# A change to a kernel

A Trainium2 kernel in raw Bass. Each change is traced through the code before it is run; then its result is given, and at the end why.

## The inputs

From the reference program:

~~~python
D_MODEL = 2048
BATCH = 1
SEQ = 256
DEPTH = 1
MEM_LEN = 256
A_HEADS = 6
A_HEAD_DIM = 128
A_KV_RANK = 256
IDX_HEADS = 16
IDX_DIM = 64
TOPK_MAX = 256
Q_BLOCK = 128
B_HEADS = 12
B_KV_HEADS = 2
B_HEAD_DIM = 64
WINDOW = 128
BAND_BLOCK = 128
C_HEADS = 4
C_HEAD_DIM = 128
NUM_BUCKETS = 32
MAX_DISTANCE = 128
EPS = 1e-6
A_WIDTH = A_HEADS * A_HEAD_DIM
B_WIDTH = B_HEADS * B_HEAD_DIM
B_KV_WIDTH = B_KV_HEADS * B_HEAD_DIM
C_WIDTH = C_HEADS * C_HEAD_DIM
N_BRANCH = 3
IN_SIZES = (A_WIDTH, A_KV_RANK, IDX_HEADS * IDX_DIM, IDX_DIM, IDX_HEADS, A_WIDTH,
            B_WIDTH, B_KV_WIDTH, B_KV_WIDTH, B_WIDTH,
            C_WIDTH, C_WIDTH,
            N_BRANCH * D_MODEL)
IN_COLS = sum(IN_SIZES)
N_META = 16
POOL_WIDTH = D_MODEL // 2
POOL_WINDOWS = (2, 4, 8, 16)
N_POOL_GROUPS = len(POOL_WINDOWS)
POOL_GROUP_DIM = POOL_WIDTH // N_POOL_GROUPS
CONV_WIDTH = D_MODEL // 2
CONV_KERNEL = 31
D_FF = 4 * D_MODEL
IN_COLS_2 = POOL_WIDTH + 2 * CONV_WIDTH + 2 * D_MODEL
def setup_inputs(seed=0):
    out = dict(first_inputs(seed))
    for name, value in second_inputs(seed + 1).items():
        if name != "x":
            out[name + "_2"] = value
    return out
def setup_inputs(seed=0):
    import zlib
    import numpy as np
    out = dict(_drawn_inputs(seed))
    spreads = {}
    factors = {'norm_g': 2.907,
     'kv_norm_g': 8.0,
     'idx_k_ln_g': 4.277,
     'idx_k_ln_b': 7.786,
     'q_norm_a': 8.0,
     'k_norm_a': 8.0,
     'q_norm_b': 8.0,
     'k_norm_b': 8.0,
     'sinks_b': 200.0,
     'mem_norm_g': 8.0,
     'q_norm_c': 8.0,
     'k_norm_c': 8.0,
     'gate_bias': 8.0,
     'b_dw_2': 200.0,
     'conv_ln_b_2': 200.0,
     'meta_2': 6.211,
     'g_pre_mix_2': 8.0,
     'pool_scale_2': 8.0,
     'conv_ln_g_2': 64.0,
     'g_post_mix_2': 8.0,
     'g_pre_mlp_2': 8.0,
     'g_post_mlp_2': 8.0}
    for name, (base, spread) in spreads.items():
        noise = np.random.default_rng([zlib.crc32(name.encode()), seed]).standard_normal(out[name].shape)
        drawn = base * np.exp(spread * noise) if base else spread * noise
        out[name] = __import__('jax').numpy.asarray(drawn.astype(out[name].dtype))
    for name, factor in factors.items():
        out[name] = (out[name] * factor).astype(out[name].dtype)
    return out
~~~

## The kernel

This version passes the check below. Parts that the changes do not touch are left out, as marked.

~~~python
import math
from contextlib import ExitStack
import numpy as np
import concourse.bass as bass
from concourse import mybir
F32 = mybir.dt.float32
F32R = mybir.dt.float32r
ALU = mybir.AluOpType
ACT = mybir.ActivationFunctionType
AX = mybir.AxisListType.X
P = 128
D = 2048
KT = D // P
T = 256
META = 16
# ... lines 16 to 30 left out
ROW = 512
SLAB = 4
STAGES = 8
COPIES = 16
PAIRS = 4
# ... lines 36 to 63 left out
class Chain:
    def __init__(self, eng, sem):
        self.eng, self.sem, self.n, self.term = eng, sem, 0, 0
    def __call__(self, ins):
        ins.then_inc(self.sem, 1)
        self.n += 1
        self.eng.wait_ge(self.sem, self.n + self.term)
    def put(self, ins):
        ins.then_inc(self.sem, 1)
        self.n += 1
def repeat(eng, count, unroll, body, chain=None, links=0):
# ... lines 75 to 94 left out
    def __init__(self, steps, parts, unroll, by_tile=0, in_turns=0):
        self.steps, self.parts, self.unroll, self.by_tile = steps, parts, unroll, by_tile
# ... lines 97 to 100 left out
        self.S = len(self.pieces)
    def place(self, slab0, group0):
        self.slab0, self.group0 = slab0, group0
# ... lines 104 to 111 left out
def build(nc, A, out):
    ctx = ExitStack()
    with ctx:
        ctx.enter_context(nc.sbuf_tensor("arena", [P, 53200], F32))
        BASE = 16512
        def at(name, kb, shape, dt=F32):
            return nc.alloc_sbuf_tensor_at(name, shape, dt, offset=BASE + int(kb * KB))
        def sem(name):
            return ctx.enter_context(nc.semaphore(name))
# ... lines 121 to 123 left out
        stage_rows = at("stage_rows", 0, [P, STAGES, 2, ROW])
        high_rows = at("high_rows", 32, [P, PAIRS, 2, ROW], F32R)
        low_rows = at("low_rows", 48, [P, PAIRS, 2, ROW], F32R)
# ... lines 127 to 136 left out
        Z = 85
# ... lines 138 to 176 left out
        x_rows = at("x_rows", Z + 106, [P, 2, D])
        meta_in = at("meta_in", Z + 68, [META, D])
        meta_t = at("meta_t", Z + 76, [P, KT, META])
# ... lines 180 to 196 left out
        mix_gain = at("mix_gain", Z + 32, [P, D])
        gain_rows = at("gain_rows", Z + 40, [P, D])
# ... lines 199 to 204 left out
        aux = ctx.enter_context(nc.psum_tensor("aux", [P, 4, 512], F32))
# ... lines 206 to 212 left out
        sinks = small[:, 56:68]
# ... lines 214 to 223 left out
        landed = [sem(f"landed{s}") for s in range(STAGES)]
        issued, high_done, split_done, used, acc_free = sem("issued"), sem("high_done"), sem("split_done"), sem("used"), sem("acc_free")
        act_link, dve_link, pool_link = sem("act_link"), sem("dve_link"), sem("pool_link")
        S = {}
        def s(name):
            if name not in S:
                S[name] = sem(name)
            return S[name]
        starts = bucket_starts()
        A = {n: (v[0] if v.shape[0] == 1 else v) for n, v in A.items()}
# ... lines 234 to 303 left out
        jobs = {}
# ... lines 305 to 313 left out
        for w, b, slabs, before in (("w_up_a", 0, 3, 0), ("w_up_c", 2, 2, 3), ("w_up_b", 1, 3, 5)):
# ... lines 315 to 329 left out
        for q in range(4):
# ... lines 331 to 335 left out
            order.append((f"w_down{q}", Job(4, [Part(A["w_down_2"], 0, [2] * 8, None, ("f_ready", 8 * q), cols=ROW, stride=ROW, row0=q * KT, rows=f_pair)], 2, LAST if q == 3 else 0)))
        slab0 = group0 = 0
        for name, job in order:
            slab0, group0 = job.place(slab0, group0)
# ... lines 340 to 351 stand in the diff
            sp.dma_start((stage_rows if p.by_rows else stage)[:, slot, 0:kt, 0:p.cols], src.rearrange("(k p) n -> p k n", p=P)).then_inc(landed[slot], 16)
        def round_high(act, job, i, u, idx):
            n, n_static = job.slab(i, u, idx)
            p, _, k, kt, _ = job.pieces[idx]
            slot, pr = n_static % STAGES, n_static % PAIRS
            act.wait_ge(landed[slot], 16 * (n_static // STAGES + 1) + i * (16 * (job.unroll * job.S // STAGES)))
            if job is jobs["w_up_first"] and idx < 3:
                act.activation(first_high[:, idx], stage_rows[:, slot], ACT.Copy).then_inc(high_done, 1)
                return
# ... lines 361 to 366 stand in the diff
            slot, pr = n_static % STAGES, n_static % PAIRS
# ... lines 368 to 373 stand in the diff
                              high[:, pr, 0:kt, 0:p.cols].bitcast(F32), ALU.subtract).then_inc(split_done, 1)
        def stream(eng, split, name, body=None, chain=None, links=0, beside=None, lead=None, hold=0, at_once=False):
            job = jobs[name]
            tail = -(-PAIRS // job.S)
            def step(i, u, known):
                for idx, (_, part, _, _, last) in enumerate(job.pieces):
                    ahead = u * job.S + idx + PAIRS
                    at = (i * job.unroll + u) * job.S + idx if lead or hold else 0
# ... lines 382 to 385 left out
                    if hold and at >= job.steps * job.S - hold:
                        pass
                    elif known:
                        n = job.slab0 + i * job.unroll * job.S + ahead
                        if n < len(stream_of_slabs):
                            j2, s2, idx2 = stream_of_slabs[n]
                            split(eng, j2, s2 // j2.unroll, s2 % j2.unroll, idx2)
                    else:
                        split(eng, job, i, ahead // job.S, ahead % job.S)
                    if last and body and not at_once:
                        body(i, u, part)
                    if beside:
                        beside((i * job.unroll + u) * job.S + idx)
            count = job.steps - tail
            looped = 0 if beside or count // job.unroll < 2 else count // job.unroll * job.unroll
# ... lines 401 to 404 left out
        def by_tile(pe, job, i, u, between):
            pieces = list(enumerate(job.pieces))[-job.by_tile:]
            for t in range(2):
                for idx, (p, part, k0, kt, _) in pieces:
                    n, n_static = job.slab(i, u, idx)
                    pr = n_static % PAIRS
                    _, bank, _ = job.group(i, u, part)
                    if t == 0:
# ... lines 413 to 415 left out
                        pe.wait_ge(split_done, STAGES + n + 1)
# ... lines 417 to 430 left out
        def first_by_tile(pe, job, between):
            g, bank, _ = job.group(0, 0, 0)
            pe.wait_ge(acc_free, g + 1)
            for t in range(2):
                for idx in range(4):
                    n, n_static = job.slab(0, 0, idx)
                    p, _, k0, kt, _ = job.pieces[idx]
                    if t == 0:
                        pe.wait_ge(split_done, STAGES + n + 1)
# ... lines 440 to 443 left out
                    high_src, low_src = (first_high[:, idx], first_low[:, idx]) if idx < 3 else (high_rows[:, n_static % PAIRS], low_rows[:, n_static % PAIRS])
# ... lines 445 to 452 left out
        def multiply(pe, job, i, u, beside=None, between=None, first_slab=None):
            for idx, (p, part, k0, kt, last) in enumerate(job.pieces):
                if job.by_tile and i * job.unroll + u == job.steps - 1 and idx >= job.S - job.by_tile:
                    if idx == job.S - job.by_tile:
                        by_tile(pe, job, i, u, between)
                    continue
                if job is jobs["w_up_first"] and idx < 4:
                    if idx == 0:
                        first_by_tile(pe, job, between)
                    continue
# ... lines 463 to 466 left out
                pr = n_static % PAIRS
                by_k = first_slab if idx < 2 else None
                if p.ready and not by_k:
                    name, before = p.ready
# ... lines 471 to 476 stand in the diff
                    first, final = k0 + k == 0, last and k == kt - 1
                    high, low = (v[:, pr, k, 0:p.cols] for v in ((high_rows, low_rows) if p.by_rows else (w_high, w_low)))
# ... lines 479 to 484 left out
                for j in range(0 if p.rows else p.cols // P):
                    bk = acc[:, 2 * bank + j, :]
                    def tile(w, k):
                        return w[:, pr, k, j * P:(j + 1) * P]
                    if p.width:
# ... lines 490 to 496 left out
                        continue
# ... lines 498 to 505 left out
                if beside:
                    beside((i * job.unroll + u) * job.S + idx)
        def group_done(eng, job, i, u, part=0):
            g, bank, last = job.group(i, u, part)
            eng.wait_ge(used, PAIRS + last + 1)
# ... lines 511 to 513 left out
        def fold(dve, dst, banks):
            return dve.tensor_reduce(dst, banks.rearrange("p j (h t) -> p j t h", h=2), AX, ALU.add)
        block = ctx.enter_context(nc.Block())
        @block.sync
        def _(sp):
# ... lines 519 to 525 stand in the diff
                if name == "mem_kv":
                    xr = x_of_rows
                    for n in range(job.S):
                        if n == 0:
                            sp.dma_start(mem_t[:, 0, :], A["mem_t"][:, 0, :]).then_inc(s("mem_in0"), 16)
                        if n < 2:
                            for k in range(2):
                                if (n, k) == (0, 1):
                                    sp.dma_start(mem_t[:, 1, :], A["mem_t"][:, 1, :]).then_inc(s("mem_in5"), 16)
                                sp.dma_start(stage_rows[:, n, k, :], A["w_mem_kv"][k * P:(k + 1) * P, n * ROW:(n + 1) * ROW]).then_inc(s(f"first_in{n}") if k == 0 else landed[n], 16)
                            sp.sem_inc(issued, 1)
                        else:
                            load_slab(sp, job, 0, 0, n)
                        for c, lo, hi in MEM_AFTER.get(n, ()):
                            sp.dma_start(mem_t[:, lo:hi, :], A["mem_t"][:, lo:hi, :]).then_inc(s(f"mem_in{c}"), 16)
                        if n in X_AFTER:
                            for c in X_AFTER[n]:
                                cols = slice(c * 512, (c + 1) * 512)
                                sp.dma_start(x_in[:, :, cols], xr[:, cols].rearrange("(t p) d -> p t d", p=P)).then_inc(s("x_in"), 16)
                        if n == 9:
# ... lines 546 to 551 stand in the diff
                t, r = e // 4, e % 4
                sp.wait_ge(s("rows_ready"), e + 1)
                sp.dma_start(out[0, t * P:(t + 1) * P, r * ROW:(r + 1) * ROW], y_rows[:, t, r * ROW:(r + 1) * ROW]).then_inc(s("stored"), 16)
            sp.wait_ge(s("stored"), 16 * 8)
        @block.gpsimd
        def _(pool):
# ... lines 558 to 576 left out
            for r in range(P // COPIES):
                first = r * COPIES
                pool.wait_ge(used, PAIRS + jobs["early"].slab0 + READ_AT + 2 * r)
# ... lines 580 to 588 left out
            for h in range(A_HEADS):
# ... lines 590 to 592 left out
                pool.tensor_tensor(mk[:, 0:P], toep[:, h, P:T], work[:, 0:P], ALU.add).then_inc(s("masked"), 1)
                pool.tensor_tensor(mk[:, P:3 * P], toep[:, h, :], work[:, P:3 * P], ALU.add).then_inc(s("masked"), 1)
# ... lines 595 to 603 left out
            def load_bias(n):
# ... lines 605 to 610 left out
                pool.dma_start(bias_ring[:, n % 2, :], A["gate_bias"][cols].partition_broadcast(P)).then_inc(s(f"bias_in{n % 2}"), 16)
# ... lines 612 to 615 left out
            for n in range(6):
                load_bias(n)
            gated(3, late[:, L_CQ:L_CQ + 4, :], L_CGATE, 4)
# ... lines 619 to 627 stand in the diff
            for g in range(4):
                pool.wait_ge(s("glu_sig"), g + 1)
                v = glu[:, 2 * g:2 * g + 2, TAPS - 1 - META:]
                pool.tensor_tensor(v, v, gate[:, g % 2, :].rearrange("p (a t) -> p a t", a=2), ALU.mult).then_inc(s("glu_done"), 1)
            for q, g in enumerate(POOL_ORDER):
# ... lines 633 to 637 left out
                for r in range(g + 1):
                    dst = window[:, r % 2, :].rearrange("p (a t) -> p a t", a=2)
                    link(pool.tensor_tensor(dst[:, :, 2 * reach - 1:TM], src[:, :, 2 * reach - 1:TM], src[:, :, reach - 1:TM - reach], ALU.add))
                    src = dst
# ... lines 642 to 650 stand in the diff
                pool.wait_ge(s("row_squared"), e + 1)
                pool.tensor_tensor(v, v, gain_rows[:, r * ROW:(r + 1) * ROW], ALU.mult).then_inc(s("y_scaled"), 1)
        @block.scalar
        def _(act):
# ... lines 655 to 666 left out
            def high_unit(pair, gain, q, first):
                act.wait_ge(s("turned_pe"), q + 1)
                for a in range(2):
                    k = 2 * q + a
                    act.activation(pair[:, k, 0, :], aux[:, q % 4, a * T:(a + 1) * T], ACT.Copy, scale=column(gain, k)).then_inc(s("pair_high"), 1)
            def high_mem(k):
                act.activation(mem_pair[:, k, 0, :], mem_t[:, k, :], ACT.Copy, scale=column("mem_norm_g", k)).then_inc(s("pair_high"), 1)
# ... lines 674 to 687 left out
            for n in range(2):
                act.wait_ge(s(f"first_in{n}"), 16)
                act.activation(high_rows[:, n, 0, :], stage_rows[:, n, 0, :], ACT.Copy).then_inc(s("first_high"), 1)
# ... lines 691 to 694 left out
                act.activation(high_rows[:, n, 1, :], stage_rows[:, n, 1, :], ACT.Copy).then_inc(high_done, 1)
# ... lines 696 to 698 left out
            def mem_evacuate(step, dst):
                banks, group = group_done(act, jobs["mem_kv"], 0, 0, step)
                act.wait_ge(acc_free, 2 + group)
                for t in range(2):
                    act.activation(dst[:, t, :], banks[:, t, :], ACT.Copy).then_inc(s("mem_rows"), 1)
                act.wait_ge(s("mem_rows"), 2 * step + 2)
# ... lines 705 to 708 left out
            def beside_mem(n):
# ... lines 710 to 712 left out
                if n == 7:
                    act.wait_ge(s("input_squared"), 1)
# ... lines 715 to 721 stand in the diff
                    for q in (2 * (n - 11), 2 * (n - 11) + 1):
                        high_unit(hT, "norm_g", q, 8)
# ... lines 724 to 734 left out
            def square_steps(name, n):
                i = stages(SQUARE_AT[name], n, 0)
                if i is None:
# ... lines 738 to 771 left out
            def head_steps(name, n):
                unit = stages(TURN_AT[name], n, 0)
                if unit is not None:
# ... lines 775 to 784 left out
                    act.activation(dst, turned_banks[:, 0:w], ACT.Copy).then_inc(s("probs_copied"), len(unit))
                for h in stages(LOGITS_AT[name], n, 1) or ():
# ... lines 787 to 798 left out
                    if kind == "B":
                        for t in range(2):
                            act.activation(esink[:, b, t:t + 1], sinks[:, c:c + 1], ACT.Exp, bias=negmax[:, b, t:t + 1]).then_inc(s("sink_exps"), 1)
            def turned_keys(dst, bank, gain, turned, count, done):
                act.wait_ge(s(turned), count)
                act.activation(dst, aux[:, bank, :].rearrange("p (a t) -> p a t", a=2), ACT.Copy, scale=gain).then_inc(s(done), 1)
            def beside_early(n):
# ... lines 806 to 819 left out
                if n == 17:
                    for a in range(2):
                        act.activation(ckv_pair[:, a, 0, :], early[:, E_CKV + a, :], ACT.Copy, scale=column("kv_norm_g", a)).then_inc(s("ckv_high"), 1)
# ... lines 823 to 825 left out
            def kv_body(i, u, part):
# ... lines 827 to 832 left out
                for t in range(2):
                    act.activation(kv_rows[:, t, r * ROW:(r + 1) * ROW], banks[:, t, :], ACT.Copy, scale=rs_col("ckv", t)).then_inc(s("kv_rows"), 1)
                act.wait_ge(s("kv_rows"), 2 * r + 2)
                act.sem_inc(acc_free, 1)
            def bkv_body(i, u, part):
                banks, group = group_done(act, jobs["bkv"], 0, 0)
                act.wait_ge(acc_free, 2 + group)
                for t in range(2):
                    act.activation(bkv[:, t, :], banks[:, t, 0:2 * P], ACT.Copy).then_inc(s("bkv_rows"), 1)
# ... lines 842 to 848 left out
            def beside_late(name):
                def steps(n):
# ... lines 851 to 868 left out
                    if n == 55:
                        act.wait_ge(s("bk_turned"), 1)
                        act.activation(kT_b[:], aux[:, 1, 0:T], ACT.Copy, scale=k_gain[:, 2:3]).then_inc(s("kb_ready"), 1)
# ... lines 872 to 883 left out
            def silu(name, first, steps, gates, rounds, n):
                r = {0: 0, 1: 1, 4: 2}.get(n, rounds)
                if r < rounds:
                    if r == 0:
                        act.wait_ge(s("gate_used"), steps)
                    silu_step(first + r, gates, r)
            def gate_groups(name, n0, split_before, beside):
                def body(i, u, part):
                    if part == 1:
                        return
                    r = i * jobs[name].unroll + u
# ... lines 895 to 903 left out
            def high_turned(pair, q, bank, turned_sem, done):
                act.wait_ge(s(turned_sem), q + 1)
                act.activation(pair[:, 2 * q:2 * q + 2, 0, :], aux[:, bank, :].rearrange("p (a t) -> p a t", a=2), ACT.Copy).then_inc(s(done), 1)
            def high_scaled(pair, q, bank, first_col, gain, turned_sem, done):
                act.wait_ge(s(turned_sem), q + 1)
                for a in range(2):
                    k = 2 * q + a
                    act.activation(pair[:, k, 0, first_col:first_col + T], aux[:, bank, a * T:(a + 1) * T], ACT.Copy,
                                   scale=column(gain, k)).then_inc(s(done), 1)
            def merged_high(name, n):
                r = MERGED_AT[name].get(n)
                if r is not None:
                    for q in (2 * r, 2 * r + 1):
                        high_turned(merged_pair, q, q % 2, "merged_turned", "merged_high")
            def beside_up_b(n):
# ... lines 919 to 925 stand in the diff
                            act.wait_ge(s("meta_squared"), r)
                        act.activation(rstd[0:META, 0:ROW], meta_in[:, r * ROW:(r + 1) * ROW], ACT.Square,
# ... lines 928 to 934 left out
            def residual_squares(n):
                r = SQUARES_AT.get(n)
                if r is None:
# ... lines 938 to 945 left out
            def residual_high(name, n):
                r = RESIDUAL_AT[name].get(n)
                if r is not None:
# ... lines 949 to 966 left out
            def d_high(name, n):
# ... lines 968 to 972 left out
                act.activation(d_pair[:, 2 * g:2 * g + 2, 0, :], tmp[:, q % 2, 0:2 * T].rearrange("p (a t) -> p a t", a=2), ACT.Copy).then_inc(s("d_high"), 1)
            rounding("glu_in", glu_body, beside_values)
            rounding("pools", beside=lambda n: d_high("pools", n))
            def layer_norm_steps(n):
# ... lines 977 to 986 left out
                if q is not None:
                    act.wait_ge(s("conv_scaled"), q + 1)
                    for k in (2 * q, 2 * q + 1):
                        act.activation(square[:, q % 2, (k % 2) * T:(k % 2 + 1) * T], conv[:, k, :], ACT.Sigmoid,
                                       bias=column("conv_ln_b_2", k), scale=column("conv_ln_g_2", k)).then_inc(s("conv_sig"), 1)
                        act.wait_ge(s("conv_sig"), k + 1)
                        act.activation(conv[:, k, :], conv[:, k, :], ACT.Identity,
                                       bias=column("conv_ln_b_2", k), scale=column("conv_ln_g_2", k)).then_inc(s("conv_affine"), 1)
            def conv_high(q):
# ... lines 996 to 998 left out
                act.activation(conv_pair[:, 2 * q:2 * q + 2, 0, :], conv[:, 2 * q:2 * q + 2, :], ACT.Copy).then_inc(s("conv_high"), 1)
            def sigmoid_rows(dst, banks, done, count):
                for t in range(2):
                    act.activation(dst[t], banks[:, t, :], ACT.Sigmoid, scale=rs_1[:, t:t + 1]).then_inc(s(done), 1)
                act.wait_ge(s(done), count)
                act.sem_inc(acc_free, 1)
            def gate_b_body(i, u, part):
                r = 4 * i + u
                banks, group = group_done(act, jobs["conv_gates"], i, u, part)
                if part == 1:
                    for a in range(2):
                        k = 2 * POOL_ORDER[r] + a
                        act.activation(y_pair[:, k, 0, :], banks[:, a, 0:T], ACT.Copy, scale=column("pool_scale_2", k)).then_inc(s("y_high"), 1)
# ... lines 1012 to 1045 left out
            def high_tile(q, t):
                for a in range(2):
                    k = 2 * q + a
                    act.activation(u2[:, k, 0, t * P:(t + 1) * P], aux[:, q, (2 * a + t) * P:(2 * a + t + 1) * P], ACT.Copy,
                                   scale=column("g_pre_mlp_2", k)).then_inc(s("u2_high"), 1)
# ... lines 1051 to 1112 left out
        def _(pe):
            def products(name, beside=None, between=None, first=None):
                job = jobs[name]
                if beside:
                    for step in range(job.steps):
                        multiply(pe, job, step // job.unroll, step % job.unroll, beside, between, None if step else first)
                    return
                repeat(pe, job.steps, job.unroll, lambda i, u: multiply(pe, job, i, u))
# ... lines 1121 to 1123 left out
            pe.sem_inc(used, PAIRS)
# ... lines 1125 to 1139 left out
            def first_products(n, k):
# ... lines 1141 to 1143 left out
                pe.wait_ge(split_done, STAGES + n + 1)
# ... lines 1145 to 1286 left out
            def beside_late(name):
                def steps(n):
# ... lines 1289 to 1402 left out
                    turn_tile(q, 0)
                    turn_tile(q, 1).then_inc(s("h2_turned"), 1)
            products("w_o_2", lambda n: mix_turn("w_o_2", n), turn_tile0)
# ... lines 1406 to 1412 stand in the diff
            dve.sem_inc(split_done, STAGES)
            dve.sem_inc(acc_free, 2)
            def bias_rows(eighth):
                dve.wait_ge(s("consts"), 3)
                for b in range(eighth * BUCKETS // 8, (eighth + 1) * BUCKETS // 8):
                    lo = T - starts[b + 1]
                    hi = T - starts[b]
                    mm = dve.tensor_scalar(brow[:, lo:hi], zrow[:, lo:hi], relT[:, b:b + 1], None, ALU.add)
# ... lines 1421 to 1423 left out
            def variance_of(r, src, inv_d, eps):
                dve.tensor_scalar(r, src, inv_d, eps, ALU.mult, ALU.add).then_inc(s("chain_var"), 1)
                dve.wait_ge(s("chain_root"), 8)
                link(dve.reciprocal(r, r))
            def chain_var(c, *parts):
                for kind, first, src, inv_d, eps in parts:
                    n = src.shape[-1]
                    link.put(dve.tensor_scalar(rs[:, RS[kind] + first:RS[kind] + first + n], src, inv_d, eps, ALU.mult, ALU.add))
# ... lines 1432 to 1460 left out
            def first_low_rows(n, k, done):
                dve.tensor_tensor(low_rows[:, n, k, :], stage_rows[:, n, k, :], high_rows[:, n, k, :].bitcast(F32), ALU.subtract).then_inc(done, 1)
# ... lines 1463 to 1469 left out
            first_low_rows(0, 1, split_done)
# ... lines 1471 to 1473 left out
            first_low_rows(1, 1, split_done)
# ... lines 1475 to 1479 left out
            def fold_into(name, dst, tile0=0, done=None):
                job = jobs[name]
                def body(i, u, part):
                    banks, group = group_done(dve, job, i, u)
                    g = i * job.unroll + u
# ... lines 1485 to 1490 left out
            def beside_mem(n):
                if n == 7:
                    dve.wait_ge(s("input_squared"), 2)
                    chain_var(0, ("x", 0, own("x", 2), 1.0 / D, EPS))
                    chain_inverse(0)
# ... lines 1496 to 1502 stand in the diff
                    for half in range(2):
                        dve.tensor_scalar(center[:, half * 64:half * 64 + 64], ident[0:64, 0:64], 1.0 / IDX_DIM, None, ALU.subtract).then_inc(s("center"), 1)
# ... lines 1505 to 1508 left out
            def ikw_body(i, u, part):
                banks, group = group_done(dve, jobs["ikw"], i, u)
                dve.wait_ge(acc_free, 2 + group)
                dve.tensor_reduce(ikw[:], banks[:, 0, :].rearrange("p (h t) -> p t h", h=2), AX, ALU.add).then_inc(acc_free, 1)
# ... lines 1513 to 1516 left out
            def index_steps(name, n):
# ... lines 1518 to 1520 left out
                for h in () if first is None else (first, first + 1):
# ... lines 1522 to 1524 left out
                    for t in range(2):
                        lo, hi = head_cols("A", t)
                        dve.scalar_tensor_tensor(out=score[:, lo:hi], in0=lg[:, h % 2, lo:hi], scalar=iw[:, t, h:h + 1], in1=score[:, lo:hi],
                                                 op0=ALU.mult, op1=ALU.add).then_inc(s("idx_added"), 1)
# ... lines 1529 to 1543 left out
            def head_logits(h):
# ... lines 1545 to 1547 left out
                products = aux[:, logits_bank(h), :]
# ... lines 1549 to 1553 left out
                for t in range(2):
                    lo, hi = head_cols(kind, t)
                    if kind == "A":
                        link.put(dve.scalar_tensor_tensor(out=l[:, lo:hi], in0=products[:, lo:hi], scalar=rs_col("aq", t * A_HEADS + c),
                                                          in1=bias_mask[b][:, lo:hi], op0=ALU.mult, op1=ALU.add))
                    elif kind == "B":
                        link.put(dve.scalar_tensor_tensor(out=l[:, lo:hi], in0=products[:, lo:hi], scalar=rs_col("bq", t * B_HEADS + c),
                                                          in1=toep[:, A_HEADS + c, T - (hi - lo):T], op0=ALU.mult, op1=ALU.add))
                if kind != "C":
                    dve.wait_ge(dve_link, link.n)
                for t in range(2):
                    lo, hi = head_cols(kind, t)
                    src = products[:, lo:hi] if kind == "C" else l[:, lo:hi]
                    link.put(dve.tensor_reduce(negmax[:, b, t:t + 1], src, AX, ALU.max))
# ... lines 1568 to 1574 stand in the diff
                    link(dve.scalar_tensor_tensor(out=negmax[:, b, :], in0=negmax[:, b, :], scalar=-1.0, in1=by_token, op0=ALU.mult, op1=ALU.mult))
                else:
                    link(dve.tensor_scalar(negmax[:, b, :], negmax[:, b, :], -1.0, None, ALU.mult))
# ... lines 1578 to 1581 left out
            def scale_probs(unit):
# ... lines 1583 to 1585 left out
                if HEADS[h0][0] == "B":
                    dve.wait_ge(s("sink_exps"), 2 * HEADS[last][1] + 2)
                    link(dve.tensor_tensor(denom[:, b0:b1, :], denom[:, b0:b1, :], esink[:, b0:b1, :], ALU.add))
# ... lines 1589 to 1616 left out
            def beside_early(n):
# ... lines 1618 to 1653 left out
                if n == 7:
                    dve.wait_ge(s("ik_products"), 3)
                    link(dve.scalar_tensor_tensor(out=ikn[:], in0=ikn[:], scalar=column("idx_k_ln_g"), in1=aux[:, 1, 0:T], op0=ALU.mult, op1=ALU.mult))
                    dve.tensor_scalar(ikn[:], ikn[:], column("idx_k_ln_b"), None, ALU.add).then_inc(s("ik_ready"), 1)
# ... lines 1658 to 1672 left out
            def beside_late(name):
                def steps(n):
# ... lines 1675 to 1724 left out
            def gated_product(name, n0, beside):
                job = jobs[name]
                def body(i, u, part):
# ... lines 1728 to 1731 left out
                    if part == 0:
# ... lines 1733 to 1735 left out
                        for t in range(2):
                            dve.tensor_tensor(tmp[:, t, 0:ROW], banks[:, t, :], bias_ring[:, n % 2, :], ALU.add).then_inc(s("gate_in"), 1)
# ... lines 1738 to 1752 left out
                    for t in range(2):
                        dve.tensor_tensor(merged[:, t, cols], merged[:, t, cols], gate[:, t, 0:ROW], ALU.add).then_inc(s("gate_used"), 1)
# ... lines 1755 to 1759 left out
            def merged_low(name, n):
                r = MERGED_AT[name].get(n - 1)
                if r is not None:
                    for q in (2 * r, 2 * r + 1):
                        low_turned(merged_pair, q, q % 2, "merged_high", "merged_ready")
            def beside_up_b(n):
                r = {3: 0, 4: 1, 6: 2}.get(n)
                if r is not None:
# ... lines 1768 to 1774 left out
            def wo_body(i, u, part):
                banks, _ = group_done(dve, jobs["w_o"], i, u)
# ... lines 1777 to 1783 stand in the diff
                dve.sem_inc(acc_free, 1)
            def residual_low(name, n):
                r = RESIDUAL_AT[name].get(n if name == "glu_in" else n - 1)
                if r is not None:
                    for q in (2 * r, 2 * r + 1):
                        low_scaled(uT, q, 2 + q % 2, META, "g_pre_mix_2", "u_high", 0)
# ... lines 1790 to 1796 stand in the diff
                    v = tmp[:, 0, 0:KT * META].rearrange("p (k t) -> p k t", k=KT)
                    link(dve.tensor_tensor(v, meta_t[:],
                                           params[:, g0:g0 + KT].unsqueeze(2).to_broadcast([P, KT, META]), ALU.mult))
# ... lines 1800 to 1802 left out
                if n == 31:
                    dve.wait_ge(s("h1_squared"), 8)
                    link(dve.tensor_reduce(rs_1, sums_1, AX, ALU.add))
                    dve.tensor_scalar(rs_1, rs_1, 1.0 / D, EPS, ALU.mult, ALU.add).then_inc(s("chain_var"), 1)
# ... lines 1807 to 1957 left out
            def conv_out_body(i, u, part):
# ... lines 1959 to 1966 left out
                for t in range(2):
                    dve.tensor_tensor(m[:, t, cols], m[:, t, cols], gate_b[:, t, cols], ALU.add).then_inc(s("m_rows"), 1)
            def mix_low(name, n):
                r = MIXED_AT[name].get(n - 1)
                if r is not None:
# ... lines 1972 to 1976 left out
            def gained(banks, r, t):
                cols = slice(r * ROW, (r + 1) * ROW)
                link.put(dve.tensor_tensor(mixed[:, t, cols], banks[:, t, :], mix_gain[:, cols], ALU.mult))
            def mixed_body(i, u, part):
                r = 2 * i + u
                if r == 3:
# ... lines 1983 to 1989 stand in the diff
                dve.wait_ge(dve_link, link.n)
                dve.sem_inc(acc_free, 1)
            _, last_bank, _ = jobs["w_o_2"].group(1, 1, 0)
            last_banks = acc[:, 2 * last_bank:2 * last_bank + 2, :]
            def add_mixed(r, t):
                v = h_rows[:, t, r * ROW:(r + 1) * ROW]
                dve.scalar_tensor_tensor(out=v, in0=mixed[:, t, r * ROW:(r + 1) * ROW], scalar=rs_2[:, t:t + 1], in1=v,
                                         op0=ALU.mult, op1=ALU.add).then_inc(s("h2_rows"), 1)
# ... lines 1998 to 2005 left out
            def last_mixed(n):
# ... lines 2007 to 2009 left out
                t = {28: 0, 31: 1}.get(n)
                if t is not None:
                    if t == 0:
# ... lines 2013 to 2015 left out
                        link(dve.tensor_reduce(rest_2, sums_2[:, :, 0:3], AX, ALU.add))
                        link(dve.tensor_scalar(rest_2, rest_2, 1.0 / D, EPS, ALU.mult, ALU.add))
                    dve.wait_ge(s("mix_squared"), 7 + t)
                    dve.tensor_scalar(rs_2[:, t:t + 1], sums_2[:, t, 3:4], 1.0 / D, rest_2[:, t:t + 1], ALU.mult, ALU.add).then_inc(s("chain_var"), 1)
# ... lines 2020 to 2054 left out
            def up_body(name, first=0):
                job = jobs[name]
                def body(i, u, part):
                    banks, _ = group_done(dve, job, i, u, part)
                    g = first + i * job.unroll + u + part
# ... lines 2060 to 2069 left out
            def down_body(q):
                job = jobs[f"w_down{q}"]
                def body(i, u, part):
                    r = i * job.unroll + u
# ... lines 2074 to 2077 left out
                    for t in range(2):
# ... lines 2079 to 2081 left out
                        else:
                            dve.tensor_tensor(v, banks[:, t, :], v, ALU.add).then_inc(s("down"), 1)
                    dve.wait_ge(s("down"), 8 * q + 2 * r + 2)
# ... lines 2085 to 2091 stand in the diff
                _, bank, _ = jobs["w_down3"].group(1, 1, 0)
                cols = slice(3 * ROW, 4 * ROW)
                for t in range(2):
# ... lines 2095 to 2099 left out
                    dve.tensor_tensor(v, acc[:, 2 * bank + t, :], v, ALU.add).then_inc(s("down"), 1)
                    dve.wait_ge(s("down"), 24 + 7 + t)
                    link.put(dve.tensor_tensor(tmp[:, t, 0:ROW], v, gain_rows[:, cols], ALU.mult))
                    dve.wait_ge(s("row_squared"), 7 + t)
                    dve.tensor_scalar(out_rs[:, t:t + 1], row_sums[:, t, 3:4], 1.0 / D, out_rest[:, t:t + 1], ALU.mult, ALU.add).then_inc(s("chain_var"), 1)
                    dve.wait_ge(s("chain_root"), 11 + t)
                    link(dve.reciprocal(out_rs[:, t:t + 1], out_rs[:, t:t + 1]))
                    for r in range(4):
# ... lines 2108 to 2110 left out
                        dve.scalar_tensor_tensor(out=v, in0=v if r < 3 else tmp[:, t, 0:ROW], scalar=out_rs[:, t:t + 1],
                                                 in1=h_rows[:, t, r * ROW:(r + 1) * ROW], op0=ALU.mult, op1=ALU.add).then_inc(s("rows_ready"), 1)
            splitting("w_up_first", first_body, beside=beside_first, at_once=True)
            for q in range(4):
                splitting(f"w_up{q}", up_body(f"w_up{q}", 0 if q else 2), 3, beside=None if q else beside_up0)
                splitting(f"w_down{q}", down_body(q))
                if q == 0:
                    dve.wait_ge(s("h2_squared"), 8)
                    link(dve.tensor_reduce(eps_3, sums_3, AX, ALU.add))
# ... lines 2120 to 2148 left out
~~~

## The check

Each version is built for the chip and then run in the instruction-level simulator with its race detector on. The run must end, and the outputs must be finite and agree with the reference within bounds. A version can fail by a data race, a semaphore race, a deadlock, NaN or inf, wrong values, a read of memory that it has not written, or a refusal by the build. The simulator fills memory that was never written with NaN and refuses most reads of bytes that still belong to an earlier tile. The race detector takes semaphore waits and drains, with what follows from them, as order. Queue order serves between TensorE's matmuls and transposes, except in the row-tile case below; on another engine it does not order a compute instruction's write after an earlier compute instruction's read, whatever the distance. It also counts as data races, when nothing orders them, two engines on one PSUM bank and 32-partition quadrant, reads included; two matmuls from different row tiles of one tiling mode into one bank and quadrant; and two Pool instructions in which different Q7 cores both read or both write the same 16 partitions, the cores being counted from each operand's start partition. A wait on an engine's compute instruction covers its earlier compute instructions. Most reads of SBUF or PSUM bytes last written under another tensor's name are refused, padding included.

## Change 1, to the kernel above

~~~diff
--- before.py
+++ after.py
@@ -340,12 +340,24 @@
             jobs[name] = job
         names = [name for name, _ in order]
         stream_of_slabs = [(job, step, idx) for _, job in order for step in range(job.steps) for idx in range(job.S)]
+        ADDED = {}
+        for q in range(3):
+            job = jobs[f"w_down{q}"]
+            for step in range(job.steps - 1):
+                for idx in range(1, job.S, 2):
+                    ADDED[job.slab0 + step * job.S + idx] = len(ADDED)
+        low_added = [sem(f"low_added{b}") for b in range(2)]
+        def wait_added(eng, n):
+            e = ADDED.get(n) if isinstance(n, int) else None
+            if e is not None:
+                eng.wait_ge(low_added[e % 2], 16 * (e // 2 + 1))
         def load_slab(sp, job, i, u, idx):
             step = i * job.unroll + u
             n, n_static = job.slab(i, u, idx)
             p, _, k, kt, _ = job.pieces[idx]
             slot = n_static % STAGES
             sp.wait_ge(split_done, n + 1)
+            wait_added(sp, n - STAGES if isinstance(n, int) else None)
             sp.sem_inc(issued, 1)
             rows = slice((p.row0 + k) * P, (p.row0 + k + kt) * P)
             src = p.w[rows, bass.ds(p.col0 + step * p.stride, p.cols)] if p.stride else p.w[POOL_ORDER[step], :, :]
@@ -361,6 +373,8 @@
             act.wait_ge(used, n + 1)
             src, high = (stage_rows, high_rows) if p.by_rows else (stage, w_high)
             act.activation(high[:, pr, 0:kt, 0:p.cols], src[:, slot, 0:kt, 0:p.cols], ACT.Copy).then_inc(high_done, 1)
+            if isinstance(n, int) and n in ADDED:
+                act.activation(low_rows[:, pr], stage_rows[:, slot], ACT.Copy, scale=-1.0).then_inc(s("low_negated"), 1)
         def subtract_low(dve, job, i, u, idx):
             n, n_static = job.slab(i, u, idx)
             p, _, k, kt, _ = job.pieces[idx]
@@ -368,6 +382,9 @@
             dve.wait_ge(high_done, n + 1)
             if job is jobs["w_up_first"] and idx < 3:
                 dve.tensor_tensor(first_low[:, idx], stage_rows[:, slot], first_high[:, idx].bitcast(F32), ALU.subtract).then_inc(split_done, 1)
+                return
+            if isinstance(n, int) and n in ADDED:
+                dve.sem_inc(split_done, 1)
                 return
             src, high, low = (stage_rows, high_rows, low_rows) if p.by_rows else (stage, w_high, w_low)
             dve.tensor_tensor(low[:, pr, 0:kt, 0:p.cols], src[:, slot, 0:kt, 0:p.cols],
@@ -471,6 +488,7 @@
                     pe.wait_ge(s(name), before + ((0 if p.stride else 2 * u) + k0 + kt + 1) // 2)
                 if not by_k:
                     pe.wait_ge(split_done, STAGES + n + 1)
+                    wait_added(pe, n)
                 for k in range(kt if p.rows else 0):
                     if by_k:
                         by_k(idx, k)
@@ -519,7 +537,7 @@
             def other_params():
                 sp.dma_start(params[:, N0:PARAMS], A["params"][:, N0:PARAMS]).then_inc(s("params_in"), 16)
                 sp.dma_start(relT[:], A["rel_bias_t"]).then_inc(s("params_in"), 16)
-                sp.dma_start(sinks, A["sinks_b"].partition_broadcast(P)).then_inc(s("sinks_in"), 16)
+                sp.dma_start(sinks, A["sinks_b"].partition_broadcast(P)).then_inc(s("params_in"), 16)
             x_of_rows = A["x"][0] if A["x"].shape[0] == 1 else A["x"]
             for name in names:
                 job = jobs[name]
@@ -546,6 +564,11 @@
                             other_params()
                     sp.wait_ge(s("pair_ready"), 8)
                     sp.dma_start(mem_in[:], A["mem"].rearrange("(t p) d -> p t d", p=P)).then_inc(s("mem_rows_in"), 16)
+                    continue
+                if name in ("w_down0", "w_down1", "w_down2"):
+                    for step in range(job.steps):
+                        for idx in range(job.S):
+                            load_slab(sp, job, step // job.unroll, step % job.unroll, idx)
                     continue
                 repeat(sp, job.steps, job.unroll, lambda i, u: [load_slab(sp, job, i, u, idx) for idx in range(job.S)])
             for e in range(8):
@@ -619,9 +642,9 @@
             for n in range(6, 10):
                 load_bias(n)
             pool.wait_ge(s("pv_copied"), len(HEADS))
-            pool.dma_start(meta_in[:], A["meta_2"]).then_inc(s("meta_in"), 16)
-            pool.dma_start(meta_t[:], A["meta_t"]).then_inc(s("meta_in"), 16)
-            pool.dma_start(x_rows[:], (A["x"][0] if A["x"].shape[0] == 1 else A["x"]).rearrange("(t p) d -> p t d", p=P)).then_inc(s("x_back"), 16)
+            pool.dma_start(meta_in[:], A["meta_2"]).then_inc(s("rows_back"), 16)
+            pool.dma_start(meta_t[:], A["meta_t"]).then_inc(s("rows_back"), 16)
+            pool.dma_start(x_rows[:], (A["x"][0] if A["x"].shape[0] == 1 else A["x"]).rearrange("(t p) d -> p t d", p=P)).then_inc(s("rows_back"), 16)
             gated(5, late[:, L_BQ:L_BQ + 6, :], L_BGATE, 6)
             for n in (10, 11):
                 load_bias(n)
@@ -642,9 +665,12 @@
                     reach *= 2
                 pool.sem_inc(s("windowed"), 1)
             pool.wait_ge(used, PAIRS + jobs["conv_out"].slab0)
-            pool.dma_start(mix_gain[:], A["g_post_mix_2"].partition_broadcast(P)).then_inc(s("mix_gain_in"), 16)
-            pool.dma_start(gain_rows[:], A["g_post_mlp_2"].partition_broadcast(P)).then_inc(s("gain_in"), 16)
-            pool.wait_ge(s("gain_in"), 16)
+            pool.dma_start(mix_gain[:], A["g_post_mix_2"].partition_broadcast(P)).then_inc(s("gains_in"), 16)
+            pool.dma_start(gain_rows[:], A["g_post_mlp_2"].partition_broadcast(P)).then_inc(s("gains_in"), 16)
+            pool.wait_ge(s("gains_in"), 32)
+            for n, e in ADDED.items():
+                pool.wait_ge(s("low_negated"), e + 1)
+                pool.dma_start(low_rows[:, n % PAIRS].bitcast(F32), stage_rows[:, n % STAGES], accum_op=ALU.add).then_inc(low_added[e % 2], 16)
             for e in range(6):
                 r, t = e // 2, e % 2
                 v = y_rows[:, t, r * ROW:(r + 1) * ROW]
@@ -715,7 +741,7 @@
                     row_squares(x_in, "x", 1, "input_squared")
                     chain_root(0)
                 if n == 10:
-                    act.wait_ge(s("params_in"), 32)
+                    act.wait_ge(s("params_in"), 48)
                 if n == 14:
                     mem_evacuate(0, mk_rows)
                 if 11 <= n < 15:
@@ -919,7 +945,7 @@
                 silu("w_up_b", 5, 16, L_BGATE, 3, n)
                 merged_high("w_up_b", n)
                 if n == 34:
-                    act.wait_ge(s("meta_in"), 32)
+                    act.wait_ge(s("rows_back"), 48)
                     act.wait_ge(s("sums_set"), 1)
                     for r in range(4):
                         if r >= 1:
@@ -1406,7 +1432,7 @@
             products("w_up_first", lambda n: turn_h2(3) if n == 4 else None, turn_rest)
             for q in range(4):
                 products(f"w_up{q}", turn_f if q == 0 else None)
-                products(f"w_down{q}", (lambda n: None) if q == 3 else None)
+                products(f"w_down{q}", lambda n: None)
         @block.vector
         def _(dve):
             link = Chain(dve, dve_link)
@@ -1496,7 +1522,7 @@
                     for t in range(2):
                         dve.tensor_scalar(x_in[:, t, :], x_in[:, t, :], rs_col("x", t), None, ALU.mult).then_inc(s("x_scaled"), 1)
                 if n == 9:
-                    dve.wait_ge(s("params_in"), 32)
+                    dve.wait_ge(s("params_in"), 48)
                     for i, (a, b) in enumerate((("q_norm_a", "k_norm_a"), ("q_norm_c", "k_norm_c"), ("q_norm_b", "k_norm_b"))):
                         link(dve.tensor_tensor(k_gain[:, i:i + 1], column(a), column(b), ALU.mult))
                 if n == 12:
@@ -1568,7 +1594,7 @@
                 dve.wait_ge(dve_link, link.n)
                 if kind == "B":
                     if c == 0:
-                        dve.wait_ge(s("sinks_in"), 16)
+                        dve.wait_ge(s("params_in"), 48)
                     link(dve.tensor_scalar(negmax[:, b, :], negmax[:, b, :], sinks[:, c:c + 1], -1.0, ALU.max, ALU.mult))
                 elif kind == "C":
                     by_token = rs[:, RS["cq"] + c:RS["cq"] + c + C_HEADS + 1:C_HEADS]
@@ -1777,7 +1803,7 @@
                 r = 2 * i + u
                 cols = slice(r * ROW, (r + 1) * ROW)
                 if r == 0:
-                    dve.wait_ge(s("x_back"), 16)
+                    dve.wait_ge(s("rows_back"), 48)
                 for t in range(2):
                     dve.tensor_tensor(h_rows[:, t, cols], banks[:, t, :], x_rows[:, t, cols], ALU.add).then_inc(s("h1_rows"), 1)
                 dve.wait_ge(s("h1_rows"), 2 * r + 2)
@@ -1790,7 +1816,7 @@
             def beside_wo(n):
                 merged_low("w_o", n)
                 if n == META_AT + 1:
-                    dve.wait_ge(s("meta_in"), 32)
+                    dve.wait_ge(s("rows_back"), 48)
                     dve.wait_ge(s("merged_ready"), 8)
                     dve.wait_ge(s("meta_squared"), 4)
                     g0 = COL["g_pre_mix_2"]
@@ -1983,7 +2009,7 @@
                     return
                 banks, _ = group_done(dve, jobs["w_o_2"], i, u)
                 if r == 0:
-                    dve.wait_ge(s("mix_gain_in"), 16)
+                    dve.wait_ge(s("gains_in"), 32)
                 for t in range(2):
                     dve.wait_ge(s("mix_squared"), 2 * r + t + 1)
                     gained(banks, r, t)
@@ -2085,7 +2111,7 @@
                     dve.sem_inc(acc_free, 1)
                 return body
             def last_down():
-                dve.wait_ge(s("gain_in"), 16)
+                dve.wait_ge(s("gains_in"), 32)
                 dve.wait_ge(s("row_squared"), 6)
                 link(dve.tensor_reduce(out_rest, row_sums[:, :, 0:3], AX, ALU.add))
                 link(dve.scalar_tensor_tensor(out=out_rest, in0=out_rest, scalar=1.0 / D, in1=eps_3, op0=ALU.mult, op1=ALU.add))
~~~

### Trace

**Step 1. Hunks in order.**
- `ADDED`, `low_added[0..1]` and `wait_added` are new. `load_slab` gains a wait on slab `n - STAGES`.
- `round_high`: for an added slab, ACT also writes `low_rows[:, pr]` as the negated `stage_rows[:, slot]` and increments `low_negated`.
- `subtract_low`: for an added slab, DVE issues only `dve.sem_inc(split_done, 1)`.
- `multiply`: PE gains `wait_added(pe, n)`.
- The sinks DMA moves from `sinks_in` to `params_in`. The waits on `params_in` go from 32 to 48.
- SP unrolls the loads of `w_down0..2`.
- `meta_in` and `x_back` become `rows_back`, waited at 48.
- `mix_gain_in` and `gain_in` become `gains_in`, waited at 32.
- Pool issues one accumulating DMA per added slab.
- PE runs every `w_down` job with a `beside`, hence statically.

**Step 2. Which slabs are added.** A `w_down` job has pieces `[2] * 8`, so S = 8, with 4 steps. `range(job.steps - 1)` gives steps 0, 1, 2, and idx is 1, 3, 5, 7. That is 12 per job and 36 in all. With s the job's slab0, the first are s+1 (e=0), s+3 (e=1), s+5 (e=2), s+7 (e=3), s+9 (e=4), and the last is s+23 (e=11). The last step, s+24..s+31, has none.

**Step 3. Do all engines see an integer n?** In `stream`, `tail` = ceil(4/8) = 1 and count = 3. With unroll 2, 3 // 2 = 1 < 2, so `looped` = 0 on ACT and DVE. The first four slabs of `w_down0` are split in the tail of `w_up0`, under `known`. SP now uses Python loops. PE with `beside` takes `for step in range(job.steps)`. Loads after `w_down0` look back 8 slabs, into its last step, which holds nothing added; loads of step 0 look back into `w_up`. The body of `job.slab` is left out, but integer inputs leave no register here.

**Step 4. Arithmetic.** `high_rows` is the fp32r rounding of the stage. `low_rows` is F32R, so the ACT copy with `scale=-1.0` writes the rounded negative, -high, if rounding is symmetric. The DMA then adds `stage_rows` in fp32, which leaves stage - high, the former low part. Its destination is `.bitcast(F32)` and its source F32, both [128, 2, 512], so there is no cast. The Trainium skill's DMA page puts accumulation on SWDGE, and Pool issues it. Each destination element is named once.

**Step 5. Buffers of the added path.** ACT writes `low_rows[:, pr]` after `act.wait_ge(used, n + 1)`. PE seeded `used` with PAIRS = 4, so slab n-4, the former owner of the pair, is consumed. Pool waits `low_negated >= e + 1`, which brings ACT's write and ACT's wait on `landed`. PE waits `low_added[e % 2] >= 16 * (e // 2 + 1)`. SP overwrites slot n%8 for slab n+8 only after `split_done >= n + 9` and that same `low_added`. Both readers of the stage are therefore covered: ACT through `low_negated`, and the DMA by its own completion.

**Step 6. Can two DMAs share one `low_added`?** e=0 and e=2 are slabs s+1 and s+5. The DMA for e=2 needs ACT's negation of s+5, which needs `used >= s + 6`, hence slab s+1 consumed by PE, hence e=0's full 16. The same holds in the middle: e=5 is s+11 and e=7 is s+15, again 4 apart. Across jobs the distance is larger. Nothing overlaps on one semaphore.

**Step 7. Merged semaphores.** `rows_back` receives 3×16 = 48, and each printed wait asks for 48. `gains_in` receives 32, with waits at 32. `params_in` receives 48, with printed waits at 48, sinks included. Any further wait on these in the omitted lines cannot be judged. No partial threshold is printed.

**Step 8. Deadlock.** Pool enters the 36-DMA loop after the gains. ACT's negation depends on `used` of slab n-4, never on a later Pool action. The six scalings that follow need `row_squared`, while `w_down3` comes after. `down_body` waits on `down`, not on Pool, in its printed lines. No cycle appears.

**Step 9. `split_done`.** It now has two kinds of increments on DVE. Take n-1 = s+4 and n = s+5.
- s+4: `dve.wait_ge(high_done, s+5)`, then a `tensor_tensor` of 1024 elements with `.then_inc(split_done, 1)`, fired at completion.
- s+5: `dve.wait_ge(high_done, s+6)`, then `dve.sem_inc(split_done, 1)`.

Does anything hold the second until the first has completed? `stream` calls the body only when `last` is true, at idx 7. s+4 is split at idx 0 and s+5 at idx 1, so no body lies between. Lines 382 to 385 are left out; as printed, `lead` and `hold` govern `at`, and the calls for `w_down` pass neither.

Could `high_done >= s+6` imply the subtraction? ACT's rounding of s+5 waits for its landing and for `used >= s+6`, which is slab s+1. The load of s+5 waited on slab s-3. None of these depends on s+4's subtraction.

**Step 10. What `sem_inc` guarantees.** The Trainium skill's PSUM page says a semaphore operation is a sequencer instruction, which waits only for earlier instructions to be dispatched, and is not a completion signal. So the increment of s+5 may arrive while the subtraction of s+4 is still running. PE's wait for s+4, `split_done >= STAGES + s + 5`, can then be met by s+5's increment, and PE reads unfinished `low_rows`. SP's load of s+12 on the same count could also overwrite a stage still being read.

The surrounding code shows the contrast: `dve.wait_ge(dve_link, link.n)` stands before `dve.sem_inc(acc_free, 1)`, and `act.wait_ge(s("kv_rows"), ...)` before its `sem_inc`. No such wait precedes the new one. `wait_added(pe, n)` does not cover s+4, because that slab is not in `ADDED`.

**Step 11. Weighing.** The added slab's own path closes in steps 5 and 6. The neighbouring even slab does not: its threshold on `split_done` can be met by either of two unordered increments. The first occurrence is around s+1 of `w_down0`, after s+0's subtraction. The consequent unordered read of `low_rows` is the same fault seen as a data race, but the ambiguous wait is met first. The remaining doubt is whether the simulator treats `sem_inc` as following DVE's earlier completions. The forecast is a semaphore race.

Verdict before the run: it fails with a semaphore race (chance of passing: 30 in 100).

### Result

The version failed with a semaphore race.

~~~text
SemaphoreRace: SP (I-1892) waits for semaphore $110 split_done >= 492, which can be met by DVE (I-19388) (incremented it to 492) and also by DVE (I-19390) (incremented it to 493): on hardware the wait may pass after either.
~~~

## Trying a fix

Steps 9 and 10 found this. SP's 492 is `n + 1` for slab 491, or STAGES plus 484 splits. I-19388 fits slab 483's subtraction, I-19390 slab 484's `dve.sem_inc`. A wait for the preceding increment must precede that line; no other printed place needs it.

~~~diff
--- before.py
+++ after.py
@@ -385,4 +385,5 @@
                 return
             if isinstance(n, int) and n in ADDED:
+                dve.wait_ge(split_done, STAGES + n)
                 dve.sem_inc(split_done, 1)
                 return
~~~

Before slab n, `split_done` has received the seed STAGES and n increments, so the new wait asks exactly for the preceding subtraction. DVE has already issued that, so the wait cannot deadlock. Later subtractions come behind the `sem_inc` in program order. What may show next is a fault the first one hid: the accumulating DMA's unrounded F32 result in F32R `low_rows`, or a left-out wait on a merged semaphore. A pass is more likely than not. Chance of passing: 77 in 100.

The patched version passed the check.

The pass confirms that the wait on the previous increment removes the race. It cures the fault, though the patched version was not run on a chip. Each added slab still skips its DVE subtraction; given up is only DVE's freedom to go past the wait while the preceding subtraction runs. The forecast's feared failures, the unrounded F32 sum and a merged semaphore, did not show, but no run tests those hunks alone. No other place to mend shows.

## Why change 1 failed

The deciding rule is the Trainium skill's PSUM page: a semaphore op is a sequencer instruction that waits only for earlier dispatch. An early increment can therefore stand in for that of a subtraction still running.

By that rule a chip can be harmed (not run): SP may refill a stage slot still being read, and PE may pass its wait on an unfinished `low_rows`. In its printed lines the kernel before the change had a completion increment on every slab's `tensor_tensor`, with no bare one between them.

The trace in hindsight. Steps 9 and 10 decided it, and they hold. The result settles step 11's doubt about whether the checker lets `sem_inc` follow earlier completions: without a wait it does not.

The possible unordered read of `low_rows` is closed in the patched version by the same wait. Step 4's "if rounding is symmetric" was assumed; the patched version passes with the plain fp32 accumulate, but no run isolates it. Steps 3, 7, 8 and 9 leaned partly on left-out lines.

To carry over. Where a bare `sem_inc` shares a counting semaphore with completion increments, check for each wait that does not count it that it is ordered after that wait, or after the increments that the wait counts. Where those increments are on compute instructions of the same engine, a wait for the preceding increment or a drain of that engine supplies the second; a wait on another engine's semaphore does so where that count itself follows from those increments.
